# A change to a kernel

A Trainium2 kernel in raw Bass. Each change is traced through the code before it is run; then its result is given, and at the end why.

## The inputs

From the reference program:

~~~python
D_MODEL = 1024
BATCH = 1
SEQ = 512
DEPTH = 2
DEC_BATCH = 8
DEC_SEQ = 1
PAST_LEN = 4096
PAGE_SIZE = 128
N_MIXERS = 2
N_MLA_LAYERS = (DEPTH + 1) // 2
N_DIL_LAYERS = DEPTH // 2
MLA_HEADS = 16
MLA_NOPE = 64
MLA_ROPE = 32
MLA_VDIM = 64
MLA_Q_LORA = 384
MLA_KV_LORA = 256
ROPE_THETA = 10000.0
MLA_BLOCK_Q = 128
DIL_GROUPS = ((128, 1), (512, 4), (2048, 16))
DIL_HEADS = 8
DIL_HEAD_DIM = 64
D_FF = 4 * D_MODEL
EPS = 1e-6
NEG_INF = -1e30
kernel_name = "mla_dilated_swa_hybrid_step"
~~~

The reference program's inputs, by name, type and shape:

~~~text
x_prompt: float32 [1, 512, 1024]
x_sample: float32 [8, 1, 1024]
cache_mla_ckv: float32 [1, 320, 128, 256]
cache_mla_kpe: float32 [1, 320, 128, 32]
page_table: int32 [8, 32]
state_dil_kv_w128: float32 [1, 8, 128, 2, 8, 64]
state_dil_kv_w512: float32 [1, 8, 512, 2, 8, 64]
state_dil_kv_w2048: float32 [1, 8, 2048, 2, 8, 64]
mla_w_dq: float32 [1, 1024, 384]
mla_g_q: float32 [1, 384]
mla_w_uq: float32 [1, 384, 1536]
mla_w_dkv: float32 [1, 1024, 288]
mla_g_kv: float32 [1, 256]
mla_w_uk: float32 [1, 256, 16, 64]
mla_w_uv: float32 [1, 256, 16, 64]
mla_w_o: float32 [1, 1024, 1024]
dil_w_qkv: float32 [1, 1024, 4608]
dil_w_o: float32 [1, 512, 1024]
norm_mix: float32 [2, 1024]
norm_ffn: float32 [2, 1024]
ffn_w_up: float32 [2, 1024, 4096]
ffn_w_down: float32 [2, 4096, 1024]
norm_final: float32 [1024]
~~~

## The kernel

This version passes the check below. Parts that the changes do not touch are left out, as marked.

~~~python
from contextlib import ExitStack
import numpy as np
import concourse.bass as bass
from concourse import mybir
F32 = mybir.dt.float32
F32R = mybir.dt.float32r
I32 = mybir.dt.int32
ALU = mybir.AluOpType
ACT = mybir.ActivationFunctionType
AX = mybir.AxisListType.X
P = 128
NS = 8
NP = 512
T = NS + NP
# ... lines 15 to 19 left out
H, NOPE, ROPE, VD = 16, 64, 32, 64
QL, KVL = 384, 256
MLA_SCALE = float((NOPE + ROPE) ** -0.5)
# ... lines 23 to 25 left out
DIL_SCALE = float(E ** -0.5)
KC = 8
MC = 256
WC = KC * MC
NB_T = NP // P
KPP = 8
# ... lines 32 to 38 stand in the diff
    def __init__(self):
        self.n, self.per, self.i = {}, {}, None
    def at(self, name, back=0):
        base = self.n.get(name, 0) - back
# ... lines 43 to 58 left out
def program(nc, io):
    with ExitStack() as ctx:
        def sb(name, shape, dt=F32, at=None):
            return (at or ctx).enter_context(nc.sbuf_tensor(name, shape, dt))
        xT = sb("xT", [P, DT, T])
        tmp = sb("tmp", [P, 4, T])
# ... lines 65 to 72 stand in the diff
        ones = sb("ones", [P, P])
        gains = sb("gains", [P, 5 * DT + 5])
        rope = sb("rope", [P, T])
        causal = sb("causal", [P, P])
# ... lines 77 to 79 left out
        heads = sb("heads", [P, P])
        sq = sb("sq", [P, 2, T])
# ... lines 82 to 85 left out
        idx = sb("idx", [P, NS * NG], I32)
        pti = sb("pti", [NS * NG, 8], I32)
        ptf = sb("ptf", [NS * NG, 8], F32)
# ... lines 89 to 93 left out
        cx = ExitStack()
# ... lines 95 to 97 left out
        cx = ExitStack()
        yn = sb("yn", [P, NB_T + 1, D], F32, cx)
        cx.close()
        cx = ExitStack()
# ... lines 102 to 108 left out
        qpe = sb("qpe", [P, H, NS], F32, cm)
        oS = sb("oS", [P, DT, NS], F32, cm)
        olat = sb("olat", [P, 2, H, NS], F32, cm)
        cx = ExitStack()
        ckvH = sb("ckvH", [P, 2, 2, T], F32R, cx)
        cq = sb("cq", [P, 3, T], F32, cx)
        v = sb("v", [P, NB_T, H * VD], F32, cx)
        cx2 = ExitStack()
        natc = sb("natc", [P, NB_T + 1, KVL + ROPE], F32, cx2)
# ... lines 118 to 120 left out
        qh = sb("qh", [96, 4, T], F32, cx2)
        kh = sb("kh", [96, 4, NP], F32, cx2)
        pr = sb("pr", [P, 2, NP], F32, cx2)
        pT = sb("pT", [P, 2, NP], F32, cx2)
        rt = sb("rt", [96, 2, T], F32, cx2)
        cx2.close()
# ... lines 127 to 133 stand in the diff
        newT = sb("newT", [32, NS], F32, cx)
        nbias = sb("nbias", [P, 2], F32, cx)
        rows = sb("rows", [P, 2], F32, cx)
# ... lines 137 to 143 stand in the diff
        cx = ExitStack()
        sN = sb("sN", [P, 3, GH, NS], F32, cx)
        vS = sb("vS", [P, 3, 4, NS], F32, cx)
        prodS = sb("prodS", [P, 3, 4, NS], F32, cx)
# ... lines 148 to 151 left out
        dq = sb("dq", [P, 3, 4, T], F32, cx)
        dk = sb("dk", [P, 3, 4, T], F32, cx)
# ... lines 154 to 164 left out
        cx = ExitStack()
        sc = sb("sc", [P, 3, 2, 8 * P], F32, cx)
        scT = sb("scT", [P, 4, 4 * P], F32, cx)
        cx.close()
# ... lines 169 to 181 stand in the diff
        spread = rope[0:GH, 0:4 * P]
        square_sum = sq[:, 0, :]
        squared = [rstd[:], sq[:, 1, :]]
        def h_mix(k, hl):
# ... lines 186 to 193 left out
        def cols(t, f):
            sl = bass.ds(f, 1) if not isinstance(f, int) else slice(f, f + 1)
# ... lines 196 to 200 left out
        def semaphore(name):
            return ctx.enter_context(nc.semaphore(name))
# ... lines 203 to 206 left out
        chunk_low = semaphore("chunk_low")
# ... lines 208 to 230 left out
        output_taken = semaphore("output_taken")
# ... lines 232 to 234 left out
        dil_exp = semaphore("dil_exp")
# ... lines 236 to 244 left out
        wuk_in = semaphore("wuk_in")
        wuv_in = semaphore("wuv_in")
        query_copied = semaphore("query_copied")
        new_products = semaphore("new_products")
# ... lines 249 to 258 stand in the diff
        weights_ready = semaphore("weights_ready")
        latent_copied = semaphore("latent_copied")
        latent_ready = semaphore("latent_ready")
# ... lines 262 to 272 left out
        dve_step = semaphore("dve_step")
# ... lines 274 to 278 left out
        gather_in = [semaphore(f"gather_in{i}") for i in range(GR)]
# ... lines 280 to 296 left out
        def due(count):
            return not isinstance(count, int) or count > 0
# ... lines 299 to 310 left out
        def pair(slot):
# ... lines 312 to 325 left out
        def _(pe):
# ... lines 327 to 337 left out
            def w_begin():
                slot = vw.n.get("w", 0) % 2
                pe.wait_ge(chunk_low, vw.tick("w"))
# ... lines 341 to 503 left out
            for f in range(DT):
                u = z_begin()
                for t in range(NB_T):
                    ins = pe.transpose(ps[:, 2 * u, t * P:(t + 1) * P], onat[:, t, f * P:(f + 1) * P], ident[:])
# ... lines 508 to 511 left out
            for k in range(2):
                for h in range(H):
                    ins = pe.matmul(ps[:, 2 * u + k, h * NS:(h + 1) * NS], wukT[:, h, k * P:(k + 1) * P],
                                    qS[0:NOPE, h, :], start=(h == 0), stop=(h == H - 1), skip_group_check=True)
            z_end(ins)
            mark["qlat"] = vw.at("tile_summed")
            pe.wait_ge(new_products, 1)
            u = z_begin()
            for k in range(2):
# ... lines 521 to 546 stand in the diff
            def sum_rows(b):
                pe.wait_ge(rows_ready, b + 1)
                c = (b % 2) * 64
                pe.matmul(ps[:, 6, c:c + 1], heads[:], rows[:, b % 2:b % 2 + 1], start=True, stop=True).then_inc(key_den_ready, 1)
            def turn_latent(b):
                pe.wait_ge(weights_ready, b + 1)
                pe.wait_ge(latent_copied, b + 1)
# ... lines 554 to 570 stand in the diff
            pe.wait_ge(latent_taken, NS)
            u = z_begin()
            for h in range(H):
                r = (h % 2) * VD
                for k in range(2):
                    ins = pe.matmul(ps[r:r + VD, 2 * u, (h // 2) * NS:(h // 2 + 1) * NS], wuv[:, k, h * VD:(h + 1) * VD],
                                    olat[:, k, h, :], start=(k == 0), stop=(k == 1), skip_group_check=True)
            z_end(ins)
            split_ready(DT + 1)
            for c in range(4):
                linear(KC, 2, MC, hA_k)
            def mlp():
                first_linear(h_ffn, EARLY)
                linear(KC, 2, MC, h_ffn)
# ... lines 585 to 613 left out
                mark.setdefault("rows", []).append(vw.at("tile_summed"))
            mark["ffn0"] = vw.at("tile_summed")
            def sample_step(tile):
                if tile == NEW_SCORES:
                    pe.wait_ge(products_ready, 1)
                    u = z_begin()
                    for hp in range(2):
                        ins = pe.matmul(ps[:, 2 * u, hp * 96:(hp + 1) * 96], half[:, hp, :],
                                        prodS[:].rearrange("p g t b -> p (g t b)"), start=(hp == 0), stop=True,
                                        skip_group_check=True)
# ... lines 624 to 650 left out
            for p_, (gi, part_) in enumerate(QKV):
# ... lines 652 to 657 left out
                src = (dq, dk, None)[part_]
# ... lines 659 to 704 left out
            def d_values(k, j):
# ... lines 706 to 710 left out
                for i, (g, t, kb, start, stop) in enumerate(d_blocks(k, j)):
                    for a in range(2):
                        h = 2 * p + a
                        ins = pe.matmul(ps[a * E:(a + 1) * E, 6 + kind, t * P:(t + 1) * P], dv[:, g, kb, h * E:(h + 1) * E],
                                        scT[:, n % 4, (2 * a + i) * P:(2 * a + i + 1) * P], start=start, stop=stop,
                                        skip_group_check=True)
# ... lines 717 to 754 left out
        def _(sp):
            vw = View()
            copied = [0]
            def chunk(*pairs):
                vw.tick("w")
                slot = (vw.n["w"] - 1) % 2
                if due(vw.at("w", 2)):
                    sp.wait_ge(chunk_low, vw.at("w", 2))
                for off, (a, b), src in pairs:
                    dst = wraw[:, slot, off:off + a * b].rearrange("p (a b) -> p a b", a=a)
                    sp.dma_start(dst, src).then_inc(chunk_in[slot], 16)
            def wsrc(w, k0, k, c0, c):
                return w[k0 * P:(k0 + k) * P, :].rearrange("(k p) m -> p k m", p=P)[:, :, c0:c0 + c] \
                    if isinstance(c0, int) else \
                    w[k0 * P:(k0 + k) * P, :].rearrange("(k p) m -> p k m", p=P)[:, :, bass.ds(c0, c)]
            def state_copies():
                for gi, (w, d) in enumerate(GROUPS):
# ... lines 772 to 774 left out
                    for b in range(NS):
                        src = io["state"][gi][b, 1:wb].rearrange("r c -> (r c)").rearrange(
                            "(u a n) -> u a n", u=cuts, a=16)
                        dst = io["ds"][gi][b, 0:wb - 1].rearrange("r c -> (r c)").rearrange(
# ... lines 779 to 782 left out
            def copy_some(n):
                for _ in range(n):
                    if copied[0] < len(copies):
                        dst, src = copies[copied[0]]
                        sp.dma_start(dst, src).then_inc(states_copied, 16)
                        copied[0] += 1
            sp.dma_start(xin[:], io["xp"].rearrange("(t p) d -> p t d", p=P)).then_inc(tokens_in, 16)
            sp.dma_start(xsin[:], io["xs"]).then_inc(tokens_in, 16)
            for dst, name in ((ident, "ident"), (ones, "ones"), (gains, "gains"), (rope, "rope"),
                              (causal, "causal"), (dist, "dist"), (sdist, "sdist"), (heads, "heads")):
                sp.dma_start(dst[:], io[name]).then_inc(constants_in, 16)
            sp.dma_start(half[:], io["half"].rearrange("p (a b) -> p a b", a=2)).then_inc(constants_in, 16)
            sp.dma_start(sel[:], io["sel"]).then_inc(constants_in, 16)
            sp.dma_start(poff[:], io["poff"]).then_inc(constants_in, 16)
            sp.dma_start(pti[:], io["pt"]).then_inc(pages_in, 16)
            chunk((0, (KC, MC), wsrc(io["w_dq"], 0, KC, 0, MC)))
            chunk((0, (KC, P), wsrc(io["w_dq"], 0, KC, MC, P)))
            chunk((0, (KC, MC), wsrc(io["w_dkv"], 0, KC, 0, MC)))
            chunk((0, (KC, ROPE), wsrc(io["w_dkv"], 0, KC, KVL, ROPE)))
            chunk((0, (2, H * VD), wsrc(io["w_uv"], 0, 2, 0, H * VD)))
            hd = 2 * (NOPE + ROPE)
            for j in range(H // 2):
                chunk((0, (3, hd), wsrc(io["w_uq"], 0, 3, j * hd, hd)),
                      (3 * hd, (2, P), wsrc(io["w_uk"], 0, 2, j * P, P)))
                if j == 1:
                    sp.wait_ge(tile_taken, mark["latents"])
                    sp.dma_start(io["ckv_p"].rearrange("(t p) c -> p t c", p=P), natc[:, 0:NB_T, 0:KVL]).then_inc(latents_stored, 16)
                    sp.dma_start(io["kpe_p"].rearrange("(t p) c -> p t c", p=P), natc[:, 0:NB_T, KVL:]).then_inc(latents_stored, 16)
                    sp.dma_start(io["ckv_s"], natc[0:NS, NB_T, 0:KVL]).then_inc(latents_stored, 16)
# ... lines 812 to 822 stand in the diff
                up, down = io["w_up"][layer], io["w_down"][layer]
                for hf in range(2):
                    for c in range(8):
                        chunk((0, (KC, MC), wsrc(up, 0, KC, (hf * 8 + c) * MC, MC)))
                        copy_some(c % 3 == 1)
                    for c in range(8):
                        chunk((0, (KC, MC), wsrc(down, hf * 16 + (c % 2) * KC, KC, (c // 2) * MC, MC)))
                        copy_some(c % 3 == 1)
            mlp(0)
            def store_nat(slot, *pairs):
                sp.wait_ge(tile_taken, mark["rows"].pop(0))
                for dst, src in pairs:
                    sp.dma_start(dst, src).then_inc(rows_stored if slot is None else nat_stored[slot], 16)
            ce = GH * E
            stored = [0]
            def store_part(gi, part_):
                wb = min(GROUPS[gi][0], PAST)
                rows = nat[0:NS, stored[0] % 2, :]
# ... lines 841 to 855 left out
            def load_keys(n):
                if n >= 4:
                    sp.wait_ge(keys_used, n - 3)
                sp.dma_start(keyS[n % 4], state_rows(n // NS, n % NS, 0)).then_inc(keyS_in[n % 4], 16)
            def load_queries(i):
                if i % 2 == 0:
                    sp.wait_ge(nat_stored[(i // 2) % 2], 16 * (i // 4 + 1))
                if i >= 2:
                    sp.wait_ge(keys_used, 4 * (i - 1))
                sp.dma_start(queryS[i % 2], io["q_scr"][i:i + 1, :].to_broadcast([P, 4 * ce]).rearrange(
                    "p (b c) -> p b c", b=4)).then_inc(queries_in[i % 2], 16)
            def load_values(n):
                if n >= 8:
                    b, gi = (n - 8) // 3, (n - 8) % 3
                    if gi < 2:
                        sp.wait_ge(vals_used, 2 * b + gi + 1)
                    else:
                        sp.wait_ge(sample_out_taken, b + 1)
                sp.dma_start(valS[n % 8], state_rows(n % 3, n // 3, 1)).then_inc(valS_in[n % 8], 16)
# ... lines 875 to 879 left out
            for p, (gi, part_) in enumerate(QKV):
# ... lines 881 to 892 left out
                if p == 1:
                    sp.wait_ge(tile_taken, mark["ffn0"])
# ... lines 895 to 897 left out
                if p == 7:
                    sp.wait_ge(keys_summed, 3 * NS)
# ... lines 900 to 906 left out
            for s_ in range(2):
                sp.wait_ge(nat_stored[s_], NATS[s_] * 16)
# ... lines 909 to 911 left out
            sp.wait_ge(tile_taken, mark["last"])
            sp.dma_start(io["yp"].rearrange("(t p) d -> p t d", p=P), yn[:, 0:NB_T, :]).then_inc(rows_stored, 16)
            sp.dma_start(io["ys"], yn[0:NS, NB_T, :]).then_inc(rows_stored, 16)
            sp.wait_ge(latents_stored, 4 * 16)
            sp.wait_ge(states_copied, 16 * len(copies))
            sp.wait_ge(rows_stored, 16 * (2 + ST_V))
        @block.vector
        def _(dve):
            vw = View()
            def link(ins):
                ins.then_inc(dve_step, 1)
                dve.wait_ge(dve_step, vw.tick("dve_step"))
# ... lines 924 to 936 left out
            def rsqrt(width):
# ... lines 938 to 943 left out
                dve.reciprocal(y, x).then_inc(inverse_ready, 1)
# ... lines 945 to 951 left out
            def add_square(f):
                n = vw.tick("norm_squared")
                if f:
# ... lines 955 to 957 left out
                    dve.tensor_tensor(square_sum, square_sum, squared[f % 2], ALU.add).then_inc(squares_added, 1)
                    vw.tick("squares_added")
            def norm_lo(f, g, h):
                dve.wait_ge(norm_high, vw.tick("norm_high"))
                dve.scalar_tensor_tensor(out=h(f, 1), in0=xT[:, f, :], scalar=gains[:, g + f:g + f + 1],
                                         in1=h(f, 0).bitcast(F32), op0=ALU.mult, op1=ALU.subtract).then_inc(norm_low, 1)
# ... lines 964 to 1027 left out
            for i in range(NI + 1):
                if i < NI:
# ... lines 1030 to 1034 left out
                    dve.tensor_scalar(nbs[:, i % 4:i % 4 + 1], mxs[:, i % 4:i % 4 + 1], -MLA_SCALE, None,
                                      ALU.mult).then_inc(max_ready, 1)
                if i % 8 in PROJECT and i < NI - 8:
                    projected(i // 8 + 1, PROJECT.index(i % 8))
                if i >= 1:
                    dve.wait_ge(probs_ready, i)
                    if due(i - 4):
                        dve.wait_ge(output_taken, i - 4)
                    dve.reciprocal(rden[:, (i - 1) % 4:(i - 1) % 4 + 1], den[:, (i - 1) % 4:(i - 1) % 4 + 1]).then_inc(reciprocal_ready, 1)
# ... lines 1044 to 1048 left out
            for k in range(2):
                dve.tensor_tensor(prod[:, k, :].rearrange("p (h b) -> p h b", h=H),
                                  ps[:, 2 * u + k, 0:P].rearrange("p (h b) -> p h b", h=H),
                                  ckvT[:, k:k + 1, 0:NS].to_broadcast([P, H, NS]), ALU.mult)
# ... lines 1053 to 1060 stand in the diff
                                    ps[32 * q:32 * q + 32, 2 * u:2 * u + 2, 0:P])
            for i in range(4):
                ins = dve.tensor_copy(qpe[32 * i:32 * i + 32, :, :], qS[64:96, :, :])
            ins.then_inc(query_copied, 1)
            dve.wait_ge(query_copied, 2)
            free(dve.memset(mall[:], 0.0))
            u = z_take()
            spread = mx[:]
# ... lines 1069 to 1106 stand in the diff
                c = (b % 2) * 64 + 8
                link(dve.tensor_copy(pnb[:], ps[:, 6, c + 2 * H:c + 3 * H]))
                for k in range(2):
# ... lines 1110 to 1135 stand in the diff
            def residual(f):
                u = z_take()
                free(dve.tensor_tensor(cols(xT, f), cols(xT, f), zt(u), ALU.add))
            for f in range(DT):
# ... lines 1140 to 1146 left out
            def mlp(last=False):
                rsqrt(D)
                for hf in range(2):
                    def up(i):
                        for j in range(4):
# ... lines 1152 to 1156 left out
                            dve.tensor_tensor(tmp[:, s_, :], tmp[:, s_, :], tmp[:, s_, :], ALU.mult).then_inc(tile_ready, 1)
# ... lines 1158 to 1175 left out
            def score_sample(n):
# ... lines 1177 to 1183 left out
                dve.tensor_tensor(prodKS[n % 2], keyS[n % 4], queryS[i % 2][:, b % 4, :], ALU.mult).then_inc(keys_used, 1)
                dve.wait_ge(keys_used, n + 1)
                dve.tensor_reduce(sS[:, gi, b, :], prodKS[n % 2].rearrange("p (h e) -> p h e", h=GH), AX,
                                  ALU.add).then_inc(keys_summed, 1)
            def sample_step(tile):
# ... lines 1189 to 1210 left out
                if tile == MAX_TURN:
# ... lines 1212 to 1214 left out
                    dve.tensor_scalar(mS[0:64, 1, :], ident[0:64, 0:64], mxs[0:64, 0:1], None, ALU.mult).then_inc(sample_max_known, 1)
# ... lines 1216 to 1223 left out
                if tile == SUM_SPREAD - 1:
# ... lines 1225 to 1227 left out
                    dve.tensor_tensor(m3, m3, sS[:, 2, :, :], ALU.add).then_inc(sample_summed, 1)
# ... lines 1229 to 1242 left out
            for p_, (gi, part_) in enumerate(QKV):
# ... lines 1244 to 1262 left out
                if p_ == 5:
                    dve.tensor_tensor(prodS[:], dq[:, :, :, 0:NS], dk[:, :, :, 0:NS], ALU.mult).then_inc(products_ready, 1)
# ... lines 1265 to 1267 left out
            def d_max(k):
# ... lines 1269 to 1272 left out
                for a in range(2):
# ... lines 1274 to 1276 left out
                    if kind == 0:
                        dve.scalar_tensor_tensor(out=sc[:, k % 3, a, 0:w], in0=dist[:, 0:w], scalar=slope, in1=flat_[:, 0:w],
                                                 op0=ALU.mult, op1=ALU.add).then_inc(dil_biased[a], 1)
                    else:
                        four = lambda x: x.rearrange("p (b n) -> p b n", b=NB_T)
                        dve.scalar_tensor_tensor(out=four(sc[:, k % 3, a, :]),
                                                 in0=dist[:, 7 * P:].rearrange("p (o n) -> p o n", o=1).to_broadcast([P, NB_T, 2 * P]),
                                                 scalar=slope, in1=four(flat_), op0=ALU.mult, op1=ALU.add).then_inc(dil_biased[a], 1)
# ... lines 1285 to 1293 left out
                dve.tensor_scalar(nb[:, k % 3, :, :], top[:, kind, :, 2 * p:2 * p + 2], -DIL_SCALE, None,
                                  ALU.mult).then_inc(dil_max_ready, 1)
            def d_out(k):
                p, kind = dil_unit(k)
                dve.wait_ge(dil_values_used, 4 * (k + 1))
                dst = oFar[:, p, :] if kind else tmp[:, (a0 + p) % 4, NS:]
                dve.tensor_copy(dst, ps[:, 6 + kind, :]).then_inc(dil_out_taken, 1)
# ... lines 1301 to 1326 left out
            dve.tensor_tensor(share[:, 1, :], share[:, 1, :], peak, ALU.mult).then_inc(shares_ready, 1)
# ... lines 1328 to 1356 left out
        def _(act):
# ... lines 1358 to 1372 left out
            def split(dst, src, z=False):
# ... lines 1374 to 1378 left out
                act.activation(dst, src, ACT.Copy).then_inc(tile_high, 1)
            def slot():
                return vw.n.get("a", 0) % 4
            def root():
                act.wait_ge(inverse_ready, vw.tick("inverse_ready"))
                act.activation(rstd[:], tmp[:, 1, :], ACT.Sqrt).then_inc(root_ready, 1)
            def squares(src, nt, zs):
                for f in range(nt):
# ... lines 1387 to 1392 left out
                    act.activation(sq[:, (n - 1) % 2, :], src(f), ACT.Square).then_inc(squares_ready, 1)
# ... lines 1394 to 1404 left out
            def norm_hi(f, g, h):
                act.activation(h(f, 0), xT[:, f, :], ACT.Copy, scale=gains[:, g + f:g + f + 1]).then_inc(norm_high, 1)
# ... lines 1407 to 1432 left out
            for i in range(NI + 2):
                if i < NI:
# ... lines 1435 to 1440 left out
                    act.activation(pr[:, i % 2, 0:(t + 1) * P], ps[:, i % 2, 0:(t + 1) * P], ACT.Exp,
                                   bias=nbs[:, i % 4:i % 4 + 1], scale=MLA_SCALE,
                                   accum_out=den[:, i % 4:i % 4 + 1]).then_inc(probs_ready, 1)
                if 1 <= i <= NI:
# ... lines 1445 to 1449 left out
                    act.activation(pT[:, j % 2, 0:w], ps[:, 2 + j % 2, 0:w], ACT.Copy).then_inc(turned_taken, 1)
                if i >= 2:
# ... lines 1452 to 1455 left out
                    act.activation(onat[:, t, h * VD:(h + 1) * VD], ps[:, 4 + j % 2, 0:VD], ACT.Copy,
                                   scale=rden[:, j % 4:j % 4 + 1]).then_inc(output_taken, 1)
# ... lines 1458 to 1466 left out
            for i in range(4):
                for q in (0, 1):
                    ins = act.activation(qrep[32 * i:32 * i + 32, q::4, :, :].rearrange("p j h b -> p j (h b)"),
                                         ps[32 * q:32 * q + 32, 2 * u:2 * u + 2, 0:P], ACT.Copy)
            ins.then_inc(query_copied, 1)
            vw.tick("tile_summed")
            act.wait_ge(query_copied, 2)
# ... lines 1474 to 1482 stand in the diff
                act.wait_ge(key_max_ready, b + 1)
                if b:
# ... lines 1485 to 1499 stand in the diff
            res0 = vw.at("tile_summed")
            for c in range(4):
                vw.tick("tile_summed", 2)
# ... lines 1503 to 1515 left out
            def mlp(last=False):
                vw.tick("tile_summed")
                root()
                for hf in range(2):
# ... lines 1520 to 1536 left out
                    for m in range(4):
                        more = not last or m < 3
# ... lines 1539 to 1551 left out
            for p_, (gi, part_) in enumerate(QKV):
                for c in range(2):
                    tile = 4 * p_ + 2 * c
                    vw.tick("tile_summed", 2 + units_after(tile))
                    if tile == MAX_SPREAD:
                        act.wait_ge(exponents_ready, 1)
                        act.activation(sS[:], sS[:], ACT.Exp, scale=DIL_SCALE)
                        act.activation(sN[:], sN[:], ACT.Exp, scale=DIL_SCALE).then_inc(sample_exp, 1)
# ... lines 1560 to 1562 left out
            def d_exp(k, i):
# ... lines 1564 to 1568 left out
                for a in range(2):
                    h = 2 * p + a
                    act.activation(sc[:, k % 3, a, c], sc[:, k % 3, a, c], ACT.Exp, bias=nb[:, k % 3, t, a:a + 1],
                                   scale=DIL_SCALE, accum_out=total[:, kind, t, h:h + 1]).then_inc(dil_exp, 1)
            def d_taken(k, j):
# ... lines 1574 to 1578 left out
                two = lambda x: x.rearrange("p (a c) -> p a c", a=2)[:, :, 0:w]
                act.activation(two(scT[:, n % 4, :]), two(ps[:, 4 + n % 2, :]), ACT.Copy).then_inc(dil_turn_taken, 1)
# ... lines 1581 to 1587 left out
            act.activation(share, share, ACT.Exp, scale=DIL_SCALE).then_inc(shares_exp, 1)
# ... lines 1589 to 1602 left out
        def _(pool):
# ... lines 1604 to 1606 left out
            def split_w():
# ... lines 1608 to 1612 left out
                ins.then_inc(chunk_low, 1)
            def split(dst, src, hi):
                pool.wait_ge(tile_high, vw.tick("a"))
                sub(dst, src, hi).then_inc(tile_low, 1)
# ... lines 1617 to 1631 left out
            for n in range(NS * NG):
                if n == 6:
                    pool.wait_ge(tile_taken, mark["qlat"])
                if due(n - GR + 1):
                    pool.wait_ge(group_summed, n - GR + 1)
                where = bass.IndirectOffsetOnAxis(ap=idx[:, n:n + 1], axis=0)
                pool.indirect_dma_start(gat[:, n % GR, 0:KPP * KVL], None, io["ckv_pool"], where).then_inc(gather_in[n % GR], 16)
                pool.indirect_dma_start(gat[:, n % GR, KPP * KVL:], None, io["kpe_pool"], where).then_inc(gather_in[n % GR], 16)
# ... lines 1640 to 1666 left out
def constants():
# ... lines 1668 to 1671 left out
    rope = np.zeros((P, T), np.float32)
    rope[64:96] = np.concatenate([np.cos(ang), np.cos(ang)])
    rope[96:128] = np.concatenate([-np.sin(ang), np.sin(ang)])
    rope[0:GH, 0:4 * P] = np.arange(4 * P)[None, :] // E == np.arange(GH)[:, None]
    i = np.arange(P)
    causal = np.where(i[None, :] <= i[:, None], 0.0, 10 * NEG).astype(np.float32)
    far = -NEG * 256
    dd = i[:, None] - i[None, :]
    table = lambda ok, value: np.where(ok, value, far)
    before, here = table(dd <= 0, dd + P), table(dd >= 0, dd)
    blocks = [before, here] * 3 + [here, table(dd >= 0, 4 * dd), table((dd >= 0) & (dd % 4 == 0), 4 * dd)]
    slopes = 2.0 ** -(np.arange(1, GH + 1))
    sd = np.concatenate([-(d * (P - i))[:, None] * slopes[None, :] / DIL_SCALE for _, d in GROUPS], 1)
    halves = np.zeros((P, 2, P), np.float32)
    halves[0:64, 0], halves[64:, 1] = 1, 1
    return {
# ... lines 1688 to 1694 stand in the diff
def kernel(**inputs):
    import concourse.bacc as bacc
    from concourse.bass_utils import run_bass_kernel_spmd
    a = {k: np.asarray(x) for k, x in inputs.items()}
    columns = lambda x: x.reshape(-1, P).T
    arrays = {
        "xp": a["x_prompt"].reshape(NP, D), "xs": a["x_sample"].reshape(NS, D),
        "ckv_pool": a["cache_mla_ckv"].reshape(-1, KPP * KVL), "kpe_pool": a["cache_mla_kpe"].reshape(-1, KPP * ROPE),
        "pt": a["page_table"].reshape(NS * NG, 8),
# ... lines 1704 to 1707 left out
        "w_uk": a["mla_w_uk"].reshape(KVL, H * NOPE),
        "w_ukT": a["mla_w_uk"].reshape(KVL, H, NOPE).transpose(2, 1, 0).reshape(NOPE, H * KVL), "w_uv": a["mla_w_uv"].reshape(KVL, H * VD),
        "w_omla": a["mla_w_o"][0], "w_qkv": a["dil_w_qkv"][0], "w_odil": a["dil_w_o"][0],
# ... lines 1711 to 1720 left out
    io, feed = {}, {}
    for name, x in arrays.items():
        x = np.ascontiguousarray(x)
        feed[f"in_{name}"] = x
        io[name] = nc.dram_tensor(f"in_{name}", x.shape, mybir.dt.from_np(x.dtype), kind="ExternalInput").ap()
    for name, shape in outs.items():
        io[name] = nc.dram_tensor(f"out_{name}", shape, F32, kind="ExternalOutput").ap()
    io["q_scr"] = nc.dram_tensor("q_scratch", (6, 4 * GH * E), F32, kind="Internal").ap()
# ... lines 1729 to 1740 left out
~~~

## The check

Each version is built for the chip and then run in the instruction-level simulator with its race detector on. The run must end, and the outputs must be finite and agree with the reference within bounds. A version can fail by a data race, a semaphore race, a deadlock, NaN or inf, wrong values, a read of memory that it has not written, or a refusal by the build. The simulator fills memory that was never written with NaN and refuses most reads of bytes that still belong to an earlier tile.

## Change 1, to the kernel above

~~~diff
--- before.py
+++ after.py
@@ -32,7 +32,7 @@
 NG = PAST // (P * KPP)
 GR = 8
 GW = KPP * (KVL + ROPE)
-KR = 3
+KR = 4
 EARLY = 5
 NEG = -1e30
 class View:
@@ -65,8 +65,8 @@
         rstd = sb("rstd", [P, T])
         wraw = sb("wraw", [P, 2, WC])
         cx = ExitStack()
-        KT = sb("KT", [P, KR, GW], F32, cx)
-        qbd0 = sb("qbd0", [P, 9, P], F32, cx)
+        KT = sb("KT", [P, KR - 1, GW], F32, cx)
+        qbd = [sb(f"qbd{i}", [P, 9, 2, 32], F32, cx) for i in range(2)]
         cx.close()
         whl = sb("whl", [P, 2, 2, WC], F32R)
         ident = sb("ident", [P, P])
@@ -127,7 +127,9 @@
         cx.close()
         cx = ExitStack()
         gat = sb("gat", [P, GR, GW], F32, cx)
-        qbd1 = sb("qbd1", [P, 9, P], F32, cx)
+        mcol = sb("mcol", [32, 32], F32, cx)
+        mrow = sb("mrow", [32, 32], F32, cx)
+        mtop = sb("mtop", [32, 32], F32, cx)
         mx = sb("mx", [P, 1], F32, cx)
         mq = sb("mq", [32, NS, 5], F32, cx)
         mall = sb("mall", [32, 1], F32, cx)
@@ -137,7 +139,7 @@
         pnew = sb("pnew", [32, 2], F32, cx)
         rdn = sb("rdn", [P, 1], F32, cx)
         pick = sb("pick", [P, H], F32, cx)
-        dnew = sb("dnew", [32, H], F32, cx)
+        dnew = sb("dnew", [H, H], F32, cx)
         pnb = sb("pnb", [P, H], F32, cx)
         cx.close()
         cm.close()
@@ -169,13 +171,18 @@
         ps = ctx.enter_context(nc.psum_tensor("ps", [P, 8, 512], F32))
         wukT = gat[0:NOPE, 6:8, :].rearrange("p a n -> p (a n)")[:, 0:H * KVL].rearrange("p (h c) -> p h c", h=H)
         wuv = gat[:, 0, 0:2 * H * VD].rearrange("p (k m) -> p k m", k=2)
-        qbd = [qbd0, qbd1]
         qrep = sq[:].rearrange("p a n -> p (a n)")[:, 0:8 * P].rearrange("p (j h b) -> p j h b", j=8, h=H)
         prod = rstd[:, 0:3 * P].rearrange("p (k n) -> p k n", k=3)
         latent = rstd[:, 0:KVL]
         flat = tmp[:].rearrange("p a n -> p (a n)")
-        pexp = flat[:, 0:4 * KPP * 32]
-        pturn = flat[:, 4 * KPP * 32:8 * KPP * 32]
+        NB = 2 * KPP * 32
+        pexp = flat[:, 0:NB]
+        pturn = flat[:, NB:2 * NB]
+        pfin = flat[:, 2 * NB:4 * NB]
+        def keyT(n):
+            if n % KR < KR - 1:
+                return KT[:, n % KR, 0:KPP * KVL], KT[:, n % KR, KPP * KVL:]
+            return wraw[:, 0, :], rstd[:, T - KPP * ROPE:]
         peak = rstd[0:GH, 0:NP]
         share = sq[0:GH].rearrange("p a n -> p (a n)")[:, 0:2 * NP].rearrange("p (k n) -> p k n", k=2)
         whole_den = sc[0:GH, 0, 0, 0:NP]
@@ -249,10 +256,11 @@
         new_scores_taken = semaphore("new_scores_taken")
         queries_spread = semaphore("queries_spread")
         keys_turned = semaphore("keys_turned")
-        keys_scored = semaphore("keys_scored")
+        pairs_scored = semaphore("pairs_scored")
         key_max_ready = semaphore("key_max_ready")
         keys_exp = semaphore("keys_exp")
         probs_turned = semaphore("probs_turned")
+        probs_placed = semaphore("probs_placed")
         group_summed = semaphore("group_summed")
         rows_ready = semaphore("rows_ready")
         key_den_ready = semaphore("key_den_ready")
@@ -521,26 +529,30 @@
                 pe.matmul(ps[0:32, 2 * u, 0:P], ones[:, 0:32], prod[:, k, :], start=(k == 0), stop=False)
             z_end(pe.matmul(ps[0:32, 2 * u, 0:P], ones[64:96, 0:32], prod[64:96, 2, :], start=False, stop=True))
             pe.wait_ge(tile_taken, vw.at("tile_summed"))
-            def score_group(n):
-                b, g = n // NG, n % NG
-                if g == 0:
+            def score_pair(b, pair):
+                if pair == 0:
                     pe.wait_ge(queries_spread, b + 1)
                     if b >= 2:
                         pe.wait_ge(keys_exp, b - 1)
-                pe.wait_ge(keys_turned, n + 1)
-                out = ps[:, 2 * (b % 2) + g // 2, (g % 2) * 256:(g % 2) * 256 + 256]
-                kt = KT[:, n % KR, 0:KPP * KVL].rearrange("p (s j q) -> p s j q", s=KPP, j=8)
-                for j in range(8):
-                    pe.matmul(out, qbd[b % 2][:, j, :], kt[:, :, j, :], start=(j == 0), stop=False)
-                pe.matmul(out, qbd[b % 2][:, 8, :], KT[:, n % KR, KPP * KVL:], start=False, stop=True).then_inc(keys_scored, 1)
+                n0 = b * NG + 2 * pair
+                pe.wait_ge(keys_turned, n0 + 2)
+                for j in range(9):
+                    for g in range(2):
+                        ckv_, kpe_ = keyT(n0 + g)
+                        moving = ckv_.rearrange("p (s j q) -> p s j q", s=KPP, j=8)[:, :, j, :] if j < 8 else kpe_
+                        for st in range(2):
+                            r = 32 * (2 * g + st)
+                            ins = pe.matmul(ps[r:r + 32, b % 2, 256 * pair:256 * pair + 256], qbd[b % 2][:, j, st, :], moving,
+                                            start=(j == 0), stop=(j == 8), skip_group_check=True)
+                ins.then_inc(pairs_scored, 1)
             def sum_keys(b):
-                pe.wait_ge(probs_turned, b + 1)
+                pe.wait_ge(probs_placed, b + 1)
                 if b >= 2:
                     pe.wait_ge(latent_copied, b - 1)
                 for c in range(NG * KPP):
                     r = 32 * (c % 4)
                     n = b * NG + c // KPP
-                    ins = pe.matmul(ps[r:r + 32, 4 + b % 2, 0:KVL], pturn[:, c * 32:(c + 1) * 32],
+                    ins = pe.matmul(ps[r:r + 32, 4 + b % 2, 0:KVL], pfin[:, c * 32:(c + 1) * 32],
                                     gat[:, n % GR, (c % KPP) * KVL:(c % KPP + 1) * KVL], start=(c < 4), stop=(c >= NG * KPP - 4))
                     if c % KPP == KPP - 1:
                         ins.then_inc(group_summed, 1)
@@ -554,17 +566,16 @@
                 c = (b % 2) * 64 + 8
                 for k in range(2):
                     pe.matmul(ps[:, 6, c + k * H:c + (k + 1) * H], latent[:, k * P:(k + 1) * P], pick[:], start=True, stop=True)
-                pe.matmul(ps[:, 6, c + 2 * H:c + 3 * H], ones[0:32, :], dnew[:], start=True, stop=True).then_inc(latent_ready, 1)
+                pe.matmul(ps[:, 6, c + 2 * H:c + 3 * H], ones[0:H, :], dnew[:], start=True, stop=True).then_inc(latent_ready, 1)
+            score_pair(0, 0)
+            score_pair(0, 1)
             for b in range(NS + 1):
-                if b < NS:
-                    score_group(NG * b)
-                    score_group(NG * b + 1)
                 if b:
                     sum_keys(b - 1)
                     sum_rows(b - 1)
-                if b < NS:
-                    score_group(NG * b + 2)
-                    score_group(NG * b + 3)
+                if b < NS - 1:
+                    score_pair(b + 1, 0)
+                    score_pair(b + 1, 1)
                 if b:
                     turn_latent(b - 1)
             pe.wait_ge(wuv_in, 16)
@@ -812,11 +823,12 @@
                     sp.dma_start(io["kpe_s"], natc[0:NS, NB_T, KVL:]).then_inc(latents_stored, 16)
                 copy_some(2)
             chunk((0, (KC, MC), wsrc(io["w_omla"], 0, KC, 0, MC)))
-            chunk((0, (KC, MC), wsrc(io["w_omla"], 0, KC, MC, MC)))
             sp.wait_ge(tile_taken, mark["onat"])
             sp.dma_start(wukT, io["w_ukT"].rearrange("p (h c) -> p h c", h=H)).then_inc(wuk_in, 16)
             sp.wait_ge(group_summed, NG * (NS - 1))
             sp.dma_start(wuv, wsrc(io["w_uv"], 0, 2, 0, H * VD)).then_inc(wuv_in, 16)
+            sp.wait_ge(pairs_scored, NS * NG // 2)
+            chunk((0, (KC, MC), wsrc(io["w_omla"], 0, KC, MC, MC)))
             chunk((0, (KC, MC), wsrc(io["w_omla"], 0, KC, 2 * MC, MC)))
             chunk((0, (KC, MC), wsrc(io["w_omla"], 0, KC, 3 * MC, MC)))
             def mlp(layer):
@@ -1053,8 +1065,8 @@
             dve.tensor_tensor(prod[64:96, 2, :].rearrange("p (h b) -> p h b", h=H), qS[64:96, :, :],
                               kpeT[64:96, 0:NS].rearrange("p (o b) -> p o b", o=1).to_broadcast([32, H, NS]),
                               ALU.mult).then_inc(new_products, 1)
-            dve.memset(qbd0[:], 0.0)
-            dve.memset(qbd1[:], 0.0)
+            for t in (*qbd, mcol, mtop):
+                dve.memset(t[:], 0.0)
             for i in range(4):
                 for q in (2, 3):
                     dve.tensor_copy(qrep[32 * i:32 * i + 32, q::4, :, :].rearrange("p j h b -> p j (h b)"),
@@ -1069,38 +1081,51 @@
             new_all = flat[0:32, 0:NS * H].rearrange("p (b h) -> p b h", b=NS)
             dve.wait_ge(tile_low, vw.at("a"))
             link(dve.tensor_tensor(new_all, ps[0:32, 2 * u, 0:P].rearrange("p (h b) -> p b h", h=H),
-                                   ident[0:32, 0:H].rearrange("p (o h) -> p o h", o=1).to_broadcast([32, NS, H]), ALU.mult))
+                                   heads[0:32, 0:H].rearrange("p (o h) -> p o h", o=1).to_broadcast([32, NS, H]), ALU.mult))
             link(dve.tensor_reduce(newT[:], new_all, AX, ALU.add))
             link(dve.tensor_copy(mq[:, :, 4], newT[:]))
+            dve.memset(pfin, 0.0)
             free(dve.memset(mall[:], 0.0))
             def turn_group(n):
-                if due(n - KR + 1):
-                    dve.wait_ge(keys_scored, n - KR + 1)
+                if n >= KR:
+                    dve.wait_ge(pairs_scored, (n - KR) // 2 + 1)
+                elif n == KR - 1:
+                    dve.wait_ge(chunk_low, 5 + H // 2)
                 dve.wait_ge(gather_in[n % GR], 32 * (n // GR + 1))
-                dve.transpose(KT[:, n % KR, :], gat[:, n % GR, :]).then_inc(keys_turned, 1)
+                if n % KR < KR - 1:
+                    dve.transpose(KT[:, n % KR, :], gat[:, n % GR, :]).then_inc(keys_turned, 1)
+                else:
+                    ckv_, kpe_ = keyT(n)
+                    dve.transpose(ckv_, gat[:, n % GR, 0:KPP * KVL])
+                    dve.transpose(kpe_, gat[:, n % GR, KPP * KVL:]).then_inc(keys_turned, 1)
             def key_max(b):
-                dve.wait_ge(keys_scored, NG * (b + 1))
-                link(dve.tensor_reduce(mx[:], ps[:, 2 * (b % 2):2 * (b % 2) + 2, :].rearrange("p a n -> p (a n)"), AX, ALU.max))
+                dve.wait_ge(pairs_scored, NG // 2 * (b + 1))
+                link(dve.tensor_reduce(mx[:], ps[:, b % 2, :], AX, ALU.max))
                 for i in range(4):
                     ins = dve.tensor_copy(mq[:, b, i:i + 1], mx[32 * i:32 * i + 32, :])
                 link(ins)
-                link(dve.tensor_reduce(mall[:], mq[:, b, :], AX, ALU.max))
+                two = lambda x: x.rearrange("p (o h) -> p o h", o=1).to_broadcast([1, 2, H])
+                link(dve.tensor_reduce(mcol[:, 0:1], mq[:, b, :], AX, ALU.max))
+                link(dve.transpose(mrow[:], mcol[:]))
+                link(dve.tensor_tensor(mtop[0:1, :].rearrange("p (q h) -> p q h", q=2), two(mrow[0:1, 0:H]), two(mrow[0:1, H:2 * H]),
+                                       ALU.max))
+                link(dve.transpose(mrow[:], mtop[:]))
                 for i in range(4):
-                    ins = dve.tensor_scalar(nbias[32 * i:32 * i + 32, b % 2:b % 2 + 1], mall[:], -MLA_SCALE, None, ALU.mult)
+                    ins = dve.tensor_scalar(nbias[32 * i:32 * i + 32, b % 2:b % 2 + 1], mrow[:, 0:1], -MLA_SCALE, None, ALU.mult)
                 ins.then_inc(key_max_ready, 1)
             def turn_probs(b):
                 dve.wait_ge(keys_exp, b + 1)
                 if b:
-                    dve.wait_ge(group_summed, NG * b)
+                    dve.wait_ge(probs_placed, b)
                 dve.transpose(pturn, pexp).then_inc(probs_turned, 1)
-                dve.tensor_tensor(rows[0:32, b % 2:b % 2 + 1], rows[0:32, b % 2:b % 2 + 1], pnew[:, b % 2:b % 2 + 1],
+                dve.tensor_tensor(rows[0:H, b % 2:b % 2 + 1], rows[0:H, b % 2:b % 2 + 1], pnew[0:H, b % 2:b % 2 + 1],
                                   ALU.add).then_inc(rows_ready, 1)
             def weights(b):
                 dve.wait_ge(key_den_ready, b + 1)
                 c = (b % 2) * 64
                 link(dve.reciprocal(rdn[:], ps[:, 6, c:c + 1]))
                 dve.tensor_scalar(pick[:], heads[:, 0:H], rdn[:, 0:1], None, ALU.mult)
-                dve.tensor_scalar(dnew[:], heads[0:32, 0:H], pnew[:, b % 2:b % 2 + 1], rdn[0:32, 0:1], ALU.mult,
+                dve.tensor_scalar(dnew[:], heads[0:H, 0:H], pnew[0:H, b % 2:b % 2 + 1], rdn[0:H, 0:1], ALU.mult,
                                   ALU.mult).then_inc(weights_ready, 1)
             def latent_out(b):
                 dve.wait_ge(latent_ready, b + 1)
@@ -1110,26 +1135,25 @@
                     ins = dve.scalar_tensor_tensor(out=olat[:, k, :, b], in0=pnb[:], scalar=ckvT[:, k, b:b + 1],
                                                    in1=ps[:, 6, c + k * H:c + (k + 1) * H], op0=ALU.mult, op1=ALU.add)
                 ins.then_inc(latent_taken, 1)
-            NK = NS * NG
-            turn_group(0)
-            turn_group(1)
-            for b in range(NS + 1):
-                if b:
-                    key_max(b - 1)
+            for n in range(4):
+                turn_group(n)
+            for b in range(NS + 2):
+                more = b < NS - 1
+                if more:
+                    turn_group(NG * b + 4)
+                    turn_group(NG * b + 5)
                 if b < NS:
-                    turn_group(NG * b + 2)
-                if b:
-                    turn_probs(b - 1)
+                    key_max(b)
+                if more:
+                    turn_group(NG * b + 6)
                 if b < NS:
-                    turn_group(NG * b + 3)
-                if b < NS - 1:
-                    turn_group(NG * b + 4)
-                if b:
+                    turn_probs(b)
+                if b >= 2:
+                    latent_out(b - 2)
+                if more:
+                    turn_group(NG * b + 7)
+                if 1 <= b <= NS:
                     weights(b - 1)
-                if b < NS - 1:
-                    turn_group(NG * b + 5)
-                if b:
-                    latent_out(b - 1)
             u = z_take()
             vw.tick("a")
             free(dve.tensor_copy(oS[:], ps[:, 2 * u, 0:DT * NS].rearrange("p (f b) -> p f b", f=DT)))
@@ -1474,9 +1498,15 @@
             def spread_queries(b):
                 for i in range(4):
                     r = slice(32 * i, 32 * i + 32)
-                    act.activation(qbd[b % 2][r, 0:8, 32 * i:32 * i + H], qrep[r, :, :, b], ACT.Copy)
-                    ins = act.activation(qbd[b % 2][r, 8, 32 * i:32 * i + H], qpe[r, :, b], ACT.Copy)
+                    c = slice(H * (i // 2), H * (i // 2 + 1))
+                    act.activation(qbd[b % 2][r, 0:8, i % 2, c], qrep[r, :, :, b], ACT.Copy)
+                    ins = act.activation(qbd[b % 2][r, 8, i % 2, c], qpe[r, :, b], ACT.Copy)
                 ins.then_inc(queries_spread, 1)
+            def latent_copy(b):
+                act.wait_ge(group_summed, NG * (b + 1))
+                if b:
+                    act.wait_ge(latent_ready, b)
+                act.activation(latent, ps[:, 4 + b % 2, 0:KVL], ACT.Copy).then_inc(latent_copied, 1)
             spread_queries(0)
             spread_queries(1)
             for b in range(NS):
@@ -1485,15 +1515,22 @@
                     act.wait_ge(probs_turned, b)
                 act.activation(pnew[:, b % 2:b % 2 + 1], newT[:, b:b + 1], ACT.Exp, bias=nbias[0:32, b % 2:b % 2 + 1],
                                scale=MLA_SCALE)
-                act.activation(pexp, ps[:, 2 * (b % 2):2 * (b % 2) + 2, :].rearrange("p a n -> p (a n)"), ACT.Exp,
-                               bias=nbias[:, b % 2:b % 2 + 1], scale=MLA_SCALE,
+                act.activation(pexp, ps[:, b % 2, :], ACT.Exp, bias=nbias[:, b % 2:b % 2 + 1], scale=MLA_SCALE,
                                accum_out=rows[:, b % 2:b % 2 + 1]).then_inc(keys_exp, 1)
                 if b + 2 < NS:
                     spread_queries(b + 2)
-                act.wait_ge(group_summed, NG * (b + 1))
+                act.wait_ge(probs_turned, b + 1)
                 if b:
-                    act.wait_ge(latent_ready, b)
-                act.activation(latent, ps[:, 4 + b % 2, 0:KVL], ACT.Copy).then_inc(latent_copied, 1)
+                    act.wait_ge(group_summed, NG * b)
+                for g in range(2):
+                    for q in range(2):
+                        dst = pfin[64 * q:64 * q + 64, :].rearrange("p (k g s h) -> p k g s h", k=2, g=2, s=KPP)[:, :, g, :, 0:H]
+                        src = pturn[64 * g:64 * g + 64, :].rearrange("p (k s h) -> p k s h", k=2, s=KPP)[:, :, :, H * q:H * (q + 1)]
+                        ins = act.activation(dst, src, ACT.Copy)
+                ins.then_inc(probs_placed, 1)
+                if b:
+                    latent_copy(b - 1)
+            latent_copy(NS - 1)
             split_w(z=False)
             split_w(z=False)
             split(hA[:, :, 0, 0:NS], oS[:], z=True)
@@ -1688,7 +1725,7 @@
         "ident": np.eye(P, dtype=np.float32), "ones": np.ones((P, P), np.float32), "rope": rope, "causal": causal,
         "dist": np.concatenate(blocks, 1).astype(np.float32), "sdist": sd.astype(np.float32),
         "half": halves.reshape(P, 2 * P),
-        "heads": (i[:, None] % 32 == i[None, :] % 32).astype(np.float32),
+        "heads": (i[:, None] % H == i[None, :] % H).astype(np.float32),
         "sel": (i[None, :] // 16 == np.arange(8)[:, None]).astype(np.float32),
         "poff": (i % 16).astype(np.float32)[:, None],
     }
~~~

### Trace

1. Hunks in order.
- KR 3→4. KT keeps 3 slots. qbd becomes two [P,9,2,32] tiles in the KT scope, and qbd1 leaves the gat scope.
- mcol, mrow and mtop [32,32] are added; dnew becomes [H,H].
- pexp and pturn shrink to 512 columns, pfin takes 1024, and keyT(3) maps onto wraw slot 0 plus the tail of rstd.
- keys_scored becomes pairs_scored; probs_placed is new.
- PE: score_pair, sum_keys on pfin, new loop order.
- SP: one w_omla chunk moves behind pairs_scored.
- DVE: memsets, heads mask, turn_group, key_max, turn_probs, weights, loop.
- ACT: spread_queries, placement copies, latent_copy. The heads constant becomes mod 16.

2. Space. qbd now takes 2·576·4 = 4608 bytes, as qbd0 alone did (9·128·4 = 4608). The gat scope loses 4608 and gains 3·128 bytes. KT is unchanged. The total shrinks.

3. Overlay sizes. GW = 8·288 = 2304 and KPP·KVL = 2048 = WC, so wraw[:,0,:] fits. KPP·ROPE = 256, so the rstd tail is 264..519, with T = 520. latent is rstd 0..255 and disjoint; prod is rstd 0..383 and overlaps 264..383. tmp has 4·520 = 2080 columns; 512+512+1024 = 2048 fits. new_all is flat 0..127, inside pexp as before.

4. Does turn_group(3) overwrite prod while PE reads it? PE's matmuls over prod end in z_end (tile_summed). DVE does z_take for that tile before new_all, then turn_group. PE finished prod by then. Closed.

5. Is wraw slot 0 free? Chunks: 2 for w_dq, 2 for w_dkv, 1 for w_uv, 8 pairs, giving 13, then omla chunk index 13 (14th). Slot = index%2, so even indices use slot 0. Index 12 (the last pair) is slot 0; index 13, the first omla, is slot 1. chunk_low ≥ 5+8 = 13 means 13 chunks are split by Pool, index 12 included. ACT's high split also reads wraw, but Pool's low split subtracts the high part and so follows it. The next chunk is index 14, slot 0, issued after pairs_scored ≥ 16 = NS·NG//2 with NG = 4. That is after every read of wraw slot 0. Closed.

6. Can moving that chunk deadlock? SP waits group_summed ≥ 28, then pairs_scored ≥ 16. PE reaches both without chunk 14: its linear calls over omla follow the sample loop. ACT's split_w(z=False) calls come after its sample loop. Pool's split_w calls may precede its gathers in left-out lines; previously two omla chunks were loaded before wukT, and ACT's two split_w calls already stood after the loop. Pool splits wait on ACT's highs, so Pool's gathers had to precede them. Closed on printed lines.

7. score_pair layout. Output rows r = 32(2g+st), bank b%2, columns 256·pair. The stationary [P,32] at qbd[:,j,st,:] has 32 columns. ACT writes partition block i into st = i%2, columns 16·(i//2). So rows 32(2g+st)+16q+h hold token block i = st+2q of group g. The rest of each column block stays zero by memset. K = 128 everywhere, so the writes are column tiles of one row tile; sharing a bank is allowed.
- Flags: start at j = 0 for each of the four quadrants. Pair 1's start clears the bits of pair 0 in the same bank and quadrant, yet pair 0 is complete (j = 8 done). Bits only, not data. Within a pair, groups lie in separate quadrants. Closed.

8. Bank reuse. Banks 0 and 1 hold scores; b ≥ 2 waits keys_exp ≥ b-1, which is batch b-2 exponentiated. key_max(b-2) read earlier, and keys_exp follows key_max_ready. Bank collision: PE writes bank (b+1)%2 while DVE/ACT read b%2. Closed. Banks 4+b%2 and 6 stay as before. Bank 0 was tile u's possible home; PE waits tile_taken before starting.

9. Does ACT free qbd in time? spread_queries(b+2) comes after wait key_max_ready ≥ b+1, which follows pairs_scored ≥ 2(b+1), so score_pair(b) is complete. The zeros: DVE memset precedes query_copied, and ACT waits query_copied 2. The memsets are followed by DVE copies that carry the increment. Closed.

10. key ring. turn_group(n≥4) waits pairs_scored ≥ (n-4)//2+1: n = 4 and 5 need 1, n = 6 and 7 need 2. The slot n-4 belongs to pair (n-4)//2. Closed. DVE's slot-3 pair of transposes carries one increment on the second; in-order completion on DVE covers the first, as strict FIFO is stated.
- transpose into wraw: wraw[:,0,:] is F32, as is gat. 32×32 blocks: 2048 columns = 64 blocks, 256 = 8 blocks. Each is a multiple of 32, so the split equals the whole.

11. key_max. mq[:,b,:] is [32,5]: four quadrant maxima and newT. mcol[p] = max over quadrants for row 16q+h. newT must hold the new score for both row halves: with heads mod 16, partitions 0..31 × H select h = p%16, so newT rows 16..31 duplicate. mrow = transpose of mcol: row 0 columns 0..31 are the maxima. two(mrow[0:1,0:H]) is [1,2,16]. mtop row 0 columns 16q+h = max(q0,q1). Transposed, column 0 holds the per-head maximum at partitions 0..31. nbias copies it to all quadrants. Each step is linked. The final tensor_scalar reads mrow after link; the next key_max writes mcol later. mcol's other columns are zeros from memset, with mrow fully written before use. Closed.
- Is mrow overwritten by the next batch before nbias is read? Same engine with many links between. Closed.
- nbias is double-buffered and ACT's pexp for b-2 read it before; key_max(b) waits pairs_scored(b), which needed keys_exp ≥ b-1. Closed.

12. pexp/pturn. pexp[p, 256·pair + 32s + token]. Transpose in 32 blocks gives pturn[32(2g+st)+token, 32(8·pair+s)+16q+h]. Token block i = st+2q, so destination partition = 64q+32st+token. The copy takes source partitions 64g..64g+63 and columns H·q, to destination 64q..64q+63, chunk (k=pair, g, s). So chunk index = 16k+8g+s = 8·(2k+g)+s, which matches c = 8·group+s in sum_keys. pfin is 32·32 columns. pfin columns 16..31 stay 0 from the memset. Closed.
- Does the memset order before ACT? DVE memset(pfin) precedes DVE key_max_ready on the same engine, with links after; ACT waits on it. Is flat free at that time? The tmp content there is guarded by the same conditions as pturn and new_all (tile_low), with pturn written later in the old code at columns 1024..2047. The last previous users of tmp are in hidden lines; the new memset stands after three links and the tile_low wait, so tmp is released as far as printed lines show.

13. pfin reuse. ACT's placement waits group_summed ≥ NG·b for b ≥ 1, which is sum_keys(b-1) done. PE's sum_keys waits probs_placed ≥ b+1. pturn overwrite waits probs_placed ≥ b. pexp overwrite waits probs_turned ≥ b. Closed. PSUM sum_keys for rows r = 32(c%4), start c < 4, quadrants separate; b ≥ 2 waits latent_copied ≥ b-1. Closed.

14. latent WAR. ACT latent_copy(b) waits latent_ready ≥ b, after turn_latent(b-1) read. Closed. The output rows of bank 4/5 are 32·(c%4)+h, with rows 16..31 of each quadrant zero since pfin is zero there. pick = heads[:,0:H]·rdn has ones at p%16, so those rows contribute zero·finite. Closed.

15. Denominators. rows[p] sums tokens for row 16q+h; heads mod 16 sums all. pnew is added only to rows 0..15, thus once. dnew is [16,16] against ones[0:16]: diagonal pnew·rdn. Closed. In turn_probs the rows add reads ACT's accumulator, under keys_exp. rows[b%2] rewritten by ACT for b+2: ordered by PE's sum_rows(b)? ACT exp(b+2) waits key_max_ready(b+3), hence pairs_scored(b+2), which PE issues after sum_rows(b). Closed.

16. Deadlock by hand. PE: pairs b=0, then loop b=0 scores batch 1, needing turns 4..7. DVE: turns 0..3; b=0 turns 4, 5 (pairs 1), key_max(0), turn 6, turn_probs(0) waits ACT keys_exp, turn 7. PE b=1: sum_keys(0) waits probs_placed 1, from ACT iteration 0. DVE b=1: turns 8, 9 need pairs_scored 3; fine. gather ring: n = 8 reuses slot 0 after group_summed ≥ 1, from sum_keys(0); DVE had only passed turn 7. DVE at b=1 waits gather 8, PE supplies independently. ACT iteration 1 waits key_max_ready 2, then exp, then group_summed 4, then latent_copy(0). PE turn_latent(0) waits weights_ready 1: DVE b=1 weights(0) after turn_probs(1), which needs keys_exp 2. PE before turn_latent(0): score_pair(2) needs turns 8..11; and keys_exp ≥ 1. Turn 11 is before weights(0); turn 11 needs pairs_scored 4. Gather 11 needs group_summed 4: done. weights(0) needs key_den_ready 1 from PE sum_rows(0). latent_out(b-2) at b=2 waits latent_ready 1, turn_latent(0): PE follows score_pair(2). Latent_copy(0) needs no latent_ready. No cycle. Last: b = 9 does latent_out(7) only; weights(7) at b = 8. Closed.

17. key_den_ready column reuse in bank 6: sum_rows(b) writes bank 6 while DVE may read it. DVE reads bank 6 in weights(b-1) and latent_out(b-1). PE sum_rows(b) runs after turn_latent(b-1) with a wait only on rows_ready ≥ b+1, that is turn_probs(b). In the new DVE order, turn_probs(b) comes in iteration b, then latent_out(b-2), then turn, then weights(b-1). Old order: iteration b+1 ran turn_probs(b) after latent_out(b-1) in iteration b, so rows_ready ordered the bank. Now is latent_out(b-2), read of bank 6 after rows_ready(b+1) fires, ordered before PE's sum_rows(b)? PE at sum_rows(b) has done turn_latent(b-1), which waits weights_ready ≥ b; weights(b-1) follows latent_out(b-2) on DVE in iteration b. So latent_out(b-2) is closed. But latent_out(b-1) occurs in iteration b+1, after turn_probs(b+1). PE sum_rows(b) waits rows_ready ≥ b+1, already given in iteration b. After turn_latent(b-1) PE proceeds to sum_keys(b), sum_rows(b), and writes bank 6 at column (b%2)·64, while DVE may be in latent_out(b-1) reading bank 6 at ((b-1)%2)·64+8. latent_out(b-1) waits latent_ready ≥ b, fired by turn_latent(b-1).

18. Is there any later wait in PE between them? sum_keys(b) waits probs_placed ≥ b+1 and latent_copied ≥ b-1: both ACT steps of iteration b, not tied to latent_out(b-1). No latent_taken wait exists until the final NS. DVE reads bank 6 in iteration b+1 after key_max(b+1) and turn_probs(b+1); PE's sum_rows(b) follows 32 matmuls. Nothing orders the two. The columns differ, but the Trainium skill's PSUM page states that any two engines on one bank and quadrant at once collide, whatever the bytes. All 128 partitions are touched by both.

19. Do turn_latent(b) and latent_out(b-1) order? turn_latent(b) waits weights_ready(b+1), from iteration b+1 after latent_out(b-1): closed. Only sum_rows(b) against latent_out(b-1) stays open, for b = 1..7. DVE's latent_out(b-1) is placed behind turn_probs(b+1), late enough to overlap PE's sum_rows(b) or to follow it.

20. Weighing: index maps, ring, overlays and termination hold. The forecast is a PSUM bank conflict on bank 6 between sum_rows(b) and latent_out(b-1), unordered on every schedule, though actual overlap depends on how the detector judges.

Verdict before the run: it fails with a data race (chance of passing: 36 in 100).

### Result

The version failed with a data race.

~~~text
PsumBankConflict: PSUM bank conflict (core 0): DVE READ(ps) and the earlier PE WRITE(ps) both use PSUM bank 6, partitions 0-31, and nothing orders them: the earlier instruction is PE instruction #1477 and engine DVE is only synchronized with PE instructions through #1468.
Prior Instruction I-1951 :  PE Matmult wait:S[rows_ready]>=2 out=[dt.float32@ps_set+3136:[[4096, 128], [1, 1]]] in=[dt.float32@rows_set+1:[[2, 128], [1, 1]], dt.float32@heads_set:[[128, 128], [1, 128]]] start_tensor_calc=True stop_tensor_calc=True tile_size=(128, 128) tile_position=(0, 0)  update:S[key_den_ready]++1
Current Instruction I-10281 : DVE TensorCopy wait:S[latent_ready]>=1 out=[dt.float32@pnb_set:[[16, 128], [1, 16]]] in=[dt.float32@ps_set+3112:[[4096, 128], [1, 16]]]  update:S[dve_step]++1
~~~

## Trying a fix

Steps 17 to 19 found it. The PE write is `sum_rows(1)` (`rows_ready` >= 2, offset 3136 = 6·512 + 64); the DVE read is `latent_out(0)`'s copy into `pnb` (`latent_ready` >= 1, offset 3112 = 3072 + 40). `sum_rows(b)` must wait for `latent_out(b - 1)`: `latent_taken` already counts exactly that.

~~~diff
--- before.py
+++ after.py
@@ -559,4 +559,6 @@
             def sum_rows(b):
                 pe.wait_ge(rows_ready, b + 1)
+                if b:
+                    pe.wait_ge(latent_taken, b)
                 c = (b % 2) * 64
                 pe.matmul(ps[:, 6, c:c + 1], heads[:], rows[:, b % 2:b % 2 + 1], start=True, stop=True).then_inc(key_den_ready, 1)
~~~

The increment sits on the last bank 6 read of `latent_out(b - 1)`, so every such read precedes the write. The risk is a deadlock: DVE first needs `key_max(b + 1)`, groups up to 4b + 10 and `turn_probs(b + 1)`. PE has by then issued `score_pair(b + 1)`, `turn_latent(b - 1)` and `sum_keys(b)`, which feed these, so no cycle appears. What remains is a fault later in the run that this one hid, in values or in the moved chunk. Chance of passing: 84 in 100.

The patched version passed the check.

The run confirms that the `latent_taken` wait orders bank 6 and leaves no deadlock; the patched version was not run on a chip. It cures the fault and keeps the change. It gives up the overlap of `sum_rows(b)` with `latent_out(b - 1)`, and PE now also stands behind `key_max(b + 1)` and `turn_probs(b + 1)`. Putting only the sums in a bank that the scores have left, 2 or 3, might be another way; it was not run, and the left-out lines could bear on it.

## Why change 1 failed

In the kernel before, `latent_out(b - 1)` stood ahead of the next trip's `turn_probs`, so `rows_ready` itself protected bank 6.

The deciding rule is in the message and in the Trainium skill's PSUM page: two engines on one bank and quadrant at once collide, even on disjoint columns. On a chip, overlap would raise `PSUM_COLLISION` and mostly give the reader wrong data.

The trace in hindsight. Steps 17 and 18 decided it. One detail in step 18 is off: it calls both waits of `sum_keys(b)` ACT steps of iteration b, but `latent_copied` ≥ b-1 is met by `latent_copy(b-2)`, which ACT runs in iteration b-1. The conclusion is unaffected, since neither wait follows `latent_out(b-1)`. Step 18 also leaves out the gather path, which orders DVE behind three of the four groups of `sum_keys(1)`, but not behind `sum_rows(1)`. Step 8's remark that bank 6 stays "as before" holds for addresses; the lost order was found at 17. Step 20's doubt about the detector is settled: it reports missing order. Steps 5, 6 and 12 leaned on left-out lines for the weight splits and earlier `tmp` users; the patched version, which keeps those parts, settles them in the simulator.

To carry over. When a software pipeline delays a PSUM reader by one trip, check whether the semaphore that lets the other engine write that bank again still fires after the read, even if the columns differ.
